# A change to a kernel

A Trainium2 kernel in Tile. Each change is traced through the code before it is run; then its result is given, and at the end why.

## The inputs

From the reference program:

~~~python
D_MODEL = 1024
BATCH = 1
SEQ = 1024
DEPTH = 2
N_A_LAYERS = DEPTH // 2
N_B_LAYERS = DEPTH - N_A_LAYERS
RET_HEADS = 4
RET_QK_DIM = 256
RET_V_DIM = 512
RET_WIDTH = RET_HEADS * RET_V_DIM
RET_QK_WIDTH = RET_HEADS * RET_QK_DIM
RET_CHUNK = 128
ROPE_BASE = 10000.0
SB_HEADS = 8
SB_QK_DIM = 128
SB_V_DIM = 256
SB_QK_WIDTH = SB_HEADS * SB_QK_DIM
SB_WIDTH = SB_HEADS * SB_V_DIM
SB_BLOCK = 128
EPS = 1e-6
kernel_name = "yoco_retention_stickbreaking_hybrid"
_drawn_inputs = setup_inputs
def setup_inputs(seed: int = 0) -> dict:
    key = jax.random.key(seed)
    ks = jax.random.split(key, 12)
    d = D_MODEL
    ret_in_cols = 2 * RET_QK_WIDTH + 2 * RET_WIDTH
    sb_in_cols = SB_QK_WIDTH + SB_WIDTH
    kv_cols = SB_QK_WIDTH + SB_WIDTH
    def gain(k, shape):
        return 1.0 + 0.02 * jax.random.normal(k, shape, jnp.float32)
    def dense(k, shape, fan_in):
        return jax.random.normal(k, shape, jnp.float32) * (fan_in ** -0.5)
    return {
        "x": jax.random.normal(ks[0], (BATCH, SEQ, d), jnp.float32),
        "ret_norm_pre": gain(ks[1], (N_A_LAYERS, d)),
        "ret_w_in": dense(ks[2], (N_A_LAYERS, d, ret_in_cols), d),
        "ret_w_out": dense(ks[3], (N_A_LAYERS, RET_WIDTH, d), RET_WIDTH),
        "ret_norm_post": gain(ks[4], (N_A_LAYERS, d)),
        "kv_norm": gain(ks[5], (d,)),
        "w_kv": dense(ks[6], (d, kv_cols), d),
        "sb_norm_pre": gain(ks[7], (N_B_LAYERS, d)),
        "sb_w_in": dense(ks[8], (N_B_LAYERS, d, sb_in_cols), d),
        "sb_w_out": dense(ks[9], (N_B_LAYERS, SB_WIDTH, d), SB_WIDTH),
        "sb_norm_post": gain(ks[10], (N_B_LAYERS, d)),
    }
def setup_inputs(seed=0):
    import zlib
    import numpy as np
    out = dict(_drawn_inputs(seed))
    spreads = {}
    factors = {'ret_norm_post': 3.309, 'kv_norm': 4.223, 'sb_norm_pre': 4.375, 'sb_norm_post': 5.052}
    for name, (base, spread) in spreads.items():
        noise = np.random.default_rng([zlib.crc32(name.encode()), seed]).standard_normal(out[name].shape)
        drawn = base * np.exp(spread * noise) if base else spread * noise
        out[name] = __import__('jax').numpy.asarray(drawn.astype(out[name].dtype))
    for name, factor in factors.items():
        out[name] = (out[name] * factor).astype(out[name].dtype)
    return out
~~~

## The kernel

This version passes the check below. Parts that the changes do not touch are left out, as marked.

~~~python
import math
from contextlib import ExitStack
import numpy as np
import concourse.bass as bass
import concourse.tile as tile
from concourse import mybir
from concourse._compat import with_exitstack
F32 = mybir.dt.float32
F32R = mybir.dt.float32r
AF = mybir.ActivationFunctionType
ALU = mybir.AluOpType
D = 1024
SEQ = 1024
HT = 512
NH = 4
QK = 256
VD = 512
NPAIR = 4
EPS = 1e-6
GAMMA = [math.exp(math.log1p(-(2.0 ** (-5.0 - h)))) for h in range(NH)]
SKEW = 2
LEAD = 2
QSCALE = 1.0 / math.sqrt(128.0)
G_PRE, G_POST, G_KV, G_SB, G_SBPOST = range(5)
@with_exitstack
def trunk(ctx, tc, xT, wts, gains, trig, ident_in, cols, out):
    nc = tc.nc
    sb = ctx.enter_context(tc.tile_pool(name="sb", bufs=1))
    ps = ctx.enter_context(tc.tile_pool(name="ps", bufs=1, space=bass.MemoryType.PSUM))
    dr = ctx.enter_context(tc.tile_pool(name="dr", bufs=1, space=bass.MemoryType.DRAM))
    BUFS = dict(xh=8, tab=2, wraw=6, whl=3, S=2, qk=1, v=4, vo=4, oT=1, A=5, sgn=2, AT=3,
                ko=2, sg=4, f2=6, acc=2, small=24, col=8, sc0=1, sc1=1, sc2=1, sc3=1, ma=2, mb=2, z=2, o=2)
    cnt = [0]
    def S(tag, shape, dt=F32):
        cnt[0] += 1
        return sb.tile([128] + list(shape), dt, tag=tag, name=f"{tag}{cnt[0]}", bufs=BUFS[tag])
    def PS(tag):
        cnt[0] += 1
        return ps.tile([128, 512], F32, tag=tag, name=f"p{tag}{cnt[0]}", bufs=BUFS[tag])
    def DRAM(name, dt):
        return dr.tile([128, 1024], dt, tag=name, name=name)
    def hl(tag):
        return S(tag, [2, 512], F32R)
    def f32(ap):
        return ap.bitcast(F32)
    def dma(dst, src, eng=nc.sync):
        eng.dma_start(dst.bitcast(F32), src.bitcast(F32))
    keep = tc.keep_in_program_order
    V, A_, G, MM = nc.vector, nc.scalar, nc.gpsimd, nc.tensor.matmul
    gn = sb.tile([128, 48], F32, name="gn")
    dma(gn[:, 0:40], gains)
    cc = sb.tile([128, 32], F32, name="cc")
    mhalf = sb.tile([128, 8], F32, name="mhalf")
    V.memset(mhalf[:], -0.5)
    warm = sb.tile([128, 8], F32, name="warm")
    A_.activation(warm[:], mhalf[:], AF.Sigmoid)
    ident = sb.tile([128, 128], F32, name="ident")
    identr = sb.tile([128, 128], F32R, name="identr")
    onesr = sb.tile([128, 128], F32R, name="onesr")
    ones = sb.tile([128, 128], F32, name="ones")
    V.memset(ones[:], 1.0)
    banks4 = ("ma", "ma", "mb", "mb")
    def late_constants():
        dma(ident[:], ident_in)
        dma(cc[:], cols)
        V.tensor_copy(identr[:], ident[:])
        V.tensor_copy(onesr[:], ones[:])
    def gcol(which, c):
        return gn[:, which * 8 + c:which * 8 + c + 1]
    def unit(idx, gain=None):
        w = S("whl", [2, 1024], F32R)
        for c in range(2):
            o = 512 * c
            raw = S("wraw", [512])
            dma(raw[:], wts[idx, :, o:o + 512])
            for a, b, g in [(p[0] - o, p[1] - o, p[2]) for p in gain if o <= p[0] < o + 512] if gain else [(0, 512, None)]:
                split((w[:, 0, o + a:o + b], w[:, 1, o + a:o + b]), raw[:, a:b], g)
        return w
    def mm3(p, lh, ll, rh, rl, start, stop, goes_on=False):
        kw = dict(skip_group_check=True) if goes_on else {}
        MM(p, lh, rh, start=start, stop=False, **kw)
        MM(p, lh, rl, start=False, stop=False, **kw)
        MM(p, ll, rh, start=False, stop=stop, **kw)
    class Chunks(list):
        def __init__(self, chunks, pre=None):
            super().__init__(chunks)
            self.pre = pre
        def __getitem__(self, i):
            x = super().__getitem__(i)
            return Chunks(x, None if i.start else self.pre) if isinstance(i, slice) else x
        def __add__(self, other):
            turn = self[-2]
            def both():
                other.pre()
                turn()
            return Chunks(list(self)[:-2] + [both, self[-1]] + list(other), self.pre)
    def ahead(n, make):
        box = {}
        def get(u):
            if u < n and u not in box:
                box[u] = make(u)
            return box.get(u)
        return get
    def proj(base, xh, typ, evac, gain=None):
        box = {}
        get = ahead(4, lambda kk: unit(base + kk, gain(kk) if gain else None))
        def chunk(j):
            kk, half, c = j // 4, j // 2 % 2, j % 2
            i = 2 * kk + c
            if j == 0:
                box["b"] = [PS(n) for n in banks4]
            w, x, banks = get(kk), xh[i], box["b"]
            if j % 4 == LEAD:
                get(kk + 1)
            for b in (2 * half, 2 * half + 1):
                bl = slice(128 * b, 128 * b + 128)
                if typ == "N":
                    n = slice(512 * c + 128 * b, 512 * c + 128 * b + 128)
                    mm3(banks[b][:], w[:, 0, n], w[:, 1, n], x[:, 0, :], x[:, 1, :], i == 0, i == 7)
                else:
                    n = slice(512 * c, 512 * c + 512)
                    mm3(banks[b][:], x[:, 0, bl], x[:, 1, bl], w[:, 0, n], w[:, 1, n], i == 0, i == 7)
            if j >= 12 and c:
                evac(2 * half, banks)
        return Chunks([lambda j=j: chunk(j) for j in range(16)], lambda: get(0))
    def outproj(base, oT, y_d, first, acc=None, tags=None):
        box = {}
        get = ahead(4, lambda ng: unit(base + ng))
        def sum_so_far(c):
            y = S("f2", [512])
            if not first:
                dma(y[:], y_d[c])
            return y
        sums = ahead(8, sum_so_far)
        def chunk(j):
            c, half = divmod(j, 2)
            ng, b = divmod(c, 2)
            w = get(ng)
            if j % 4 == LEAD:
                get(ng + 1)
            if half == 0:
                box["p"] = PS(tags[c % 4] if tags and c < 4 else banks4[c % 4])
                sums(c)
                if not first:
                    sums(c + 1)
                    sums(c + 2)
            p, y = box["p"], sums(c)
            for e in (2 * half, 2 * half + 1):
                n = slice(256 * e + 128 * b, 256 * e + 128 * b + 128)
                mm3(p[:], w[:, 0, n], w[:, 1, n], oT()[e][:, 0, :], oT()[e][:, 1, :], e == 0, e == 3)
            if half == 0:
                return
            if first:
                A_.activation(y[:], p[:], AF.Copy)
            else:
                V.tensor_tensor(y[:], p[:], y[:], ALU.add)
            dma(y_d[c], y[:])
            if acc is not None:
                sumsq(acc, y[:], c)
        return Chunks([lambda j=j: chunk(j) for j in range(16)], lambda: get(0))
    def merge(main, *sides, nxt=None):
        done = [0] * len(sides)
        for i, m in enumerate(main):
            if nxt and nxt.pre and i == len(main) - 2:
                nxt.pre()
            m()
            for k, (steps, lead, tail) in enumerate(sides):
                n = len(main) - lead - tail
                upto = min(len(steps), len(steps) * max(0, i + 1 - lead) // n)
                while done[k] < upto:
                    steps[done[k]]()
                    done[k] += 1
    def sumsq(acc, src, c):
        if c == 0:
            acc.append(S("acc", [512]))
            A_.activation(acc[0][:], src, AF.Square)
        else:
            t = S("f2", [512])
            A_.activation(t[:], src, AF.Square)
            G.tensor_tensor(acc[0][:], acc[0][:], t[:], ALU.add)
    def rstd_col(acc):
        p = PS("z")
        for b in range(4):
            MM(p[:, b:b + 1], acc[:, 128 * b:128 * b + 128], ones[:, 0:1], start=True, stop=True)
        ms = S("small", [4])
        V.tensor_scalar(ms[:], p[:, 0:4], 1.0 / D, EPS, ALU.mult, ALU.add)
        col = S("col", [4])
        G.tensor_tensor(col[:], ms[:], mhalf[:, 0:4], ALU.pow)
        return col
    def diag(col):
        d = hl("sgn")
        for b in range(4):
            n = slice(128 * b, 128 * b + 128)
            V.tensor_scalar(d[:, 0, n], ident[:], col[:, b:b + 1], None, ALU.mult)
            V.scalar_tensor_tensor(d[:, 1, n], ident[:], col[:, b:b + 1], f32(d[:, 0, n]), ALU.mult, ALU.subtract)
        return d
    def keep_row(d):
        p = PS("z")
        for l in range(2):
            MM(p[:], onesr[:], d[:, l, :], start=l == 0, stop=l == 1)
        row = S("acc", [512])
        A_.activation(row[:], p[:], AF.Copy)
        return row
    def split(dst, src, scale=None):
        if scale is None:
            A_.activation(dst[0], src, AF.Copy)
            V.tensor_tensor(dst[1], src, f32(dst[0]), ALU.subtract)
        else:
            A_.activation(dst[0], src, AF.Copy, scale=scale)
            V.scalar_tensor_tensor(dst[1], src, scale, f32(dst[0]), ALU.mult, ALU.subtract)
    def flat(x):
        return x[:, :, :].rearrange("p a b -> p (a b)")
    st_d = [[DRAM(f"st{h}{d}", F32R) for d in range(2)] for h in range(NH)]
    y_d = [[dr.tile([128, 512], F32, tag=f"y{t}{c}", name=f"y{t}{c}") for c in range(8)] for t in range(2)]
    h_d = [[DRAM(f"h{t}{c}", F32) for c in range(4)] for t in range(2)]
    k_d = [DRAM(f"k{h}", F32R) for h in range(8)]
    v_d = [[DRAM(f"v{p}{b}", F32R) for b in range(4)] for p in range(NPAIR)]
    class Ctx:
        pass
    xp = xT.rearrange("(c k p) t -> k p c t", c=2, k=4, p=128)
    def a_load(t, i, tag):
        raw = S(tag, [1024])
        dma(raw[:].rearrange("p (c t) -> p c t", c=2), xp[i][:, :, HT * t:HT * t + HT])
        return raw
    def a_prep(t):
        X = Ctx()
        X.xh, X.T, X.raw = [None] * 8, [None] * 4, [None] * 4
        X.cos, X.sin = S("tab", [512]), S("tab", [512])
        def tables():
            dma(X.cos[:], trig[0, :, HT * t:HT * t + HT])
            dma(X.sin[:], trig[1, :, HT * t:HT * t + HT])
        tags = ["A"] * 5 + ["AT"] * 3
        def norm(k):
            i, c = k % 4, k // 4
            if t and c == 0:
                X.raw[i] = a_load(t, i, "S")
                if i == 3:
                    tables()
            src = X.raw[i][:, 512 * c:512 * c + 512]
            V.scalar_tensor_tensor(src, src, gcol(G_PRE, k), X.row[:], ALU.mult, ALU.mult)
            x = X.xh[k] = hl("xh")
            split((x[:, 0, :], x[:, 1, :]), src)
        def sums(i):
            raw = X.raw[i]
            q = [raw[:, 256 * n:256 * n + 256] for n in range(4)]
            X.T[i] = []
            a, b = S("f2", [2, 256]), S("f2", [2, 256])
            V.tensor_tensor(a[:, 0], q[0], q[1], ALU.subtract)
            V.tensor_tensor(a[:, 1], q[2], a[:, 0], ALU.subtract)
            V.tensor_tensor(b[:, 0], q[2], q[0], ALU.subtract)
            V.tensor_tensor(b[:, 1], q[3], a[:, 1], ALU.subtract)
            for f in (a, b):
                x = S(tags.pop(0), [2, 2, 256], F32R)
                split((x[:, :, 0, :], x[:, :, 1, :]), f[:])
                X.T[i] += [x[:, 0], x[:, 1]]
        if t:
            return X, [f for i in range(4) for f in (lambda i=i: norm(i), lambda i=i: norm(4 + i), lambda i=i: sums(i))]
        first = Ctx()
        first.xh = [None] * 8
        def load(k):
            i, c = k % 4, k // 4
# ... lines 262 to 265 left out
            if k == 0:
                first.o = S("oT", [4, 2, 512], F32R)
            if k == 4:
                first.o = S("qk", [4, 2, 512], F32R)
            x = first.xh[k] = first.o[:, k % 4]
            split((x[:, 0, :], x[:, 1, :]), src, gcol(G_PRE, k))
            if k == 0:
                first.acc = S("acc", [512])
                A_.activation(first.acc[:], src, AF.Square)
            else:
                f = S("f2", [512])
                A_.activation(f[:], src, AF.Square)
                V.tensor_tensor(first.acc[:], first.acc[:], f[:], ALU.add)
        def stat1():
            tables()
            first.col = rstd_col(first.acc)
        def stat2():
            first.d = diag(first.col)
        def stat3():
            X.row = keep_row(first.d)
        return X, first, [lambda k=k: load(k) for k in range(8)], \
            [stat1, stat2, stat3] + [lambda k=k: norm(k) for k in range(8)], [lambda i=i: sums(i) for i in range(4)]
    def a_stats(t):
        box = {}
        def sq(i):
            for k in (2 * i - 2, 2 * i - 1):
                if k < 0:
                    continue
                raw = box[k]
                if k == 0:
                    box["acc"] = S("acc", [512])
                    A_.activation(box["acc"][:], raw[:], AF.Square)
                else:
                    A_.activation(raw[:], raw[:], AF.Square)
                    G.tensor_tensor(box["acc"][:], box["acc"][:], raw[:], ALU.add)
            for k in (2 * i, 2 * i + 1):
                if k < 8:
                    raw = box[k] = S("sg", [512])
                    dma(raw[:], xT[128 * k:128 * k + 128, HT * t:HT * t + HT])
        def col():
            box["col"] = rstd_col(box["acc"])
        def dia():
            box["d"] = diag(box["col"])
        def row():
            rowh[0] = keep_row(box["d"])
# ... lines 311 to 321 left out
    class AHead:
        def __init__(self, t, h, X):
            self.t, self.h, self.X, self.base = t, h, X, 16 * h
        def qk(self):
# ... lines 326 to 335 left out
        def vput(self, tb, src, c):
            x = self.v[tb] = hl("v")
            split((x[:, 0, :], x[:, 1, :]), src, c)
        def gput(self, tb, src):
            g = self.sg[tb] = S("sg", [512])
            A_.activation(g[:], src, AF.Sigmoid)
            V.tensor_tensor(g[:], src, g[:], ALU.mult)
        def first_v(self, X):
            self.v = [None] * 4
            def evac(n, bv):
                vc = S("small", [4])
                V.tensor_tensor(vc[:], X.col[:], cc[:, 4 * self.h:4 * self.h + 4], ALU.mult)
                for b in (n, n + 1):
                    self.vput(b, bv[b][:], vc[:, b:b + 1])
            return proj(self.base + 4, X.xh, "V", evac)
        def first_g(self):
            self.sg = [None] * 4
            def evac(n, bg):
                for b in (n, n + 1):
                    self.gput(b, bg[b][:])
            return proj(self.base + 8, self.X.xh, "V", evac)
        def vg(self):
            X, base, h = self.X, self.base, self.h
            self.v, self.sg = [None] * 4, [None] * 4
            box = {"S": [None, None]}
            def left(n, i):
                w = S("whl", [2, 1024], F32R)
                if n == 5:
# ... lines 364 to 366 left out
                    def load(which, kk):
                        raw = S("wraw", [512])
                        dma(raw[:], wts[base + 4 + 4 * which + kk, :, cl])
                        return raw[:]
# ... lines 371 to 390 left out
                return w
            def right(n, kt, tb):
                tl = slice(128 * tb, 128 * tb + 128)
                if n in (1, 2, 3):
                    x, o = X.xh[kt + (0 if n == 1 else 4)], 0 if n == 3 else 256
                    return [x[:, l, o + 128 * tb:o + 128 * tb + 128] for l in range(2)]
                return [X.T[kt][{5: 0, 6: 1, 7: 2, 4: 3}[n]][:, l, tl] for l in range(2)]
            def copy(p):
                c = S("f2", [512])
                A_.activation(c[:], p[:], AF.Copy)
                return c
            def plus(c, p):
                V.tensor_tensor(c[:], p[:], c[:], ALU.add)
                return c[:]
# ... lines 405 to 438 left out
            return Chunks([lambda n=n, i=i, kk=kk: chunk(n, i, kk) for n, i in order for kk in range(2)], lambda: get(0))
        def out(self, y_d, acc=None, tags=None):
            return outproj(self.base + 12, lambda: self.oT, y_d, self.h == 0, acc, tags)
        def scores(self):
# ... lines 443 to 481 left out
            def state_in():
                for d in range(2):
                    s = hl("ko")
                    dma(flat(s), st_d[h][d][:])
                    self.state.append(s)
# ... lines 487 to 508 left out
            def normed():
                ib, p, r, nb = late.pop(0)
                if ib % 2 == 0:
                    self.on2 = S("sgn", [1024])
                on = self.on2[:, 512 * (ib % 2):512 * (ib % 2) + 512]
                A_.activation(on, p[:], AF.Identity, scale=r[:], bias=nb[:])
                self.on.append(on)
# ... lines 516 to 521 left out
        def begin(self):
            steps = self.mix()
            self.left = steps[self.nmix:]
            return steps[:self.nmix]
        def rest(self):
            return self.left if self.nmix else self.mix()
        def tail(self):
            return self.rest() + self.gate(), 1, 4
        def gate(self):
            o = S("qk" if self.h == NH - 1 else "oT", [4, 2, 512], F32R)
            self.oT = [o[:, e] for e in range(4)]
            def step(ib):
                on = self.on[ib]
                V.tensor_tensor(on, on, self.sg[ib][:], ALU.mult)
                pt = PS("z")
                il = slice(128 * ib, 128 * ib + 128)
                for e in range(4):
                    nc.tensor.transpose(pt[:, 128 * e:128 * e + 128], on[:, 128 * e:128 * e + 128], ident[:])
                split((o[:, :, 0, il], o[:, :, 1, il]), pt[:].rearrange("p (e n) -> p e n", e=4))
            return [lambda ib=ib: step(ib) for ib in range(4)]
    def a_post(t, y_d, acc):
        box = {}
        def stat1():
            box["col"] = rstd_col(acc[0])
        def stat2():
            box["d"] = diag(box["col"])
        def row():
            box["rows"] = keep_row(box["d"])
            box["acc"] = S("acc", [512])
        def load(k):
            y, raw = box[k] = pair(k) if t else (S("vo", [512]), S("vo", [512]))
            dma(y[:], y_d[k])
            dma(raw[:], xT[128 * k:128 * k + 128, HT * t:HT * t + HT])
        def add(k):
            c2, c = divmod(k, 2)
            y, raw = box[k]
            V.scalar_tensor_tensor(y[:], y[:], gcol(G_POST, k), box["rows"][:], ALU.mult, ALU.mult)
            (V if t else G).tensor_tensor(y[:], y[:], raw[:], ALU.add)
            dma(h_d[t][c2][:, 512 * c:512 * c + 512], y[:])
        def square(k):
            y, raw = box[k]
            if k == 0:
                A_.activation(box["acc"][:], y[:], AF.Square)
            else:
                A_.activation(raw[:], y[:], AF.Square)
                G.tensor_tensor(box["acc"][:], box["acc"][:], raw[:], ALU.add)
        def stat3():
            colh[t] = rstd_col(box["acc"])
        return [stat1, stat2, row] + in_turn(8, 3 if t else 0, load, add, square) + [stat3]
    def in_turn(n, lead, load, add, square=None):
        def step(k):
            if k == 0:
                for i in range(lead):
# ... lines 575 to 583 left out
    def pair(k):
        if k % 3 == 2:
            return S("tab", [512]), S("tab", [512])
        x = S("S", [2, 512])
        return x[:, 0], x[:, 1]
    def c_prep(t):
        X = Ctx()
        X.xh = [None] * 8
        box = {}
        def load(k):
            c2, c = divmod(k, 2)
            if c == 0:
                raw = box["raw"] = S("A", [2, 512])
                dma(flat(raw), h_d[t][c2][:])
                V.tensor_tensor(raw[:], raw[:], rowh[0][:].unsqueeze(1).broadcast_to([128, 2, 512]), ALU.mult)
            x = X.xh[k] = hl("xh")
            split((x[:, 0, :], x[:, 1, :]), box["raw"][:, c])
        return X, [lambda k=k: load(k) for k in range(8)]
    def c_stats(t):
        box = {}
        def dia():
            box["d"] = diag(colh[t])
        def row():
            rowh[0] = keep_row(box["d"])
        return [dia, row]
    def gkq(kk):
        return [(512 * c + 256 * s, 512 * c + 256 * s + 256, gcol((G_KV, G_SB)[s], 2 * kk + c))
                for c in range(2) for s in range(2)]
    def gone(which):
        return lambda kk: [(512 * c, 512 * c + 512, gcol(which, 2 * kk + c)) for c in range(2)]
    class CPair:
        def __init__(self, t, pr, X):
            self.t, self.pr, self.X, self.base, self.off = t, pr, X, 64 + 16 * pr, HT * t
            self.oT = [None] * 4
            self.A = [[], []]
# ... lines 619 to 641 left out
        def gproj(self):
            self.sg = []
            def evac(n, bg):
                for b in (n, n + 1):
                    g = S("sg", [512])
                    A_.activation(g[:], bg[b][:], AF.Sigmoid)
                    V.tensor_tensor(g[:], bg[b][:], g[:], ALU.mult)
                    self.sg.append(g)
            return proj(self.base + 8, self.X.xh, "N", evac, gone(G_SB))
        def out(self, y_d, acc=None):
            return outproj(self.base + 12, lambda: self.oT, y_d, self.pr == 0, acc)
        def rows(self, hh):
            box = {}
            def row(tb, part):
# ... lines 656 to 660 left out
                W = off + w
# ... lines 662 to 678 left out
        def tail(self):
            self.gate0()
            st, gate = self.mix(1)
            return st + [gate], 3, 1
        def mix(self, hh):
# ... lines 684 to 686 left out
            box = {}
            def turn(i):
                own, s = blocks[i]
                t0 = s if own else 0
# ... lines 691 to 703 left out
            def mul(i):
# ... lines 705 to 709 left out
                for e in range(2):
                    el = slice(128 * e, 128 * e + 128)
                    mm3(box["po"][e][:, tl], vh[:, el], vl[:, el], at[i][:, 0, tl], at[i][:, 1, tl], i == 0, i == nb - 1)
            def step(i):
                if i < nb:
                    turn(i)
                if i >= SKEW:
                    mul(i - SKEW)
# ... lines 718 to 725 left out
            return [lambda i=i: step(i) for i in range(nb + SKEW)], gate
    def c_post(t, y_d, acc):
        box = {}
        def stat1():
            box["col"] = rstd_col(acc[0])
        def stat2():
            box["d"] = diag(box["col"])
        def row():
            box["rows"] = keep_row(box["d"])
        def load(k):
            c2, c = divmod(k, 2)
            y, raw = box[k] = pair(k)
            dma(y[:], y_d[k])
            dma(raw[:], h_d[t][c2][:, 512 * c:512 * c + 512])
        def add(k):
            y, raw = box[k]
            V.scalar_tensor_tensor(y[:], y[:], gcol(G_SBPOST, k), box["rows"][:], ALU.mult, ALU.mult)
            V.tensor_tensor(y[:], y[:], raw[:], ALU.add)
            dma(out[128 * k:128 * k + 128, HT * t:HT * t + HT], y[:])
        return [stat1, stat2, row] + in_turn(8, 2, load, add)
    def finish(t, P, y_d):
        w = [[None, None] for _ in range(4)]
        hs, y, acc, box = [], [], S("acc", [512]), {}
# ... lines 749 to 757 left out
        def fetch():
            f = S("oT", [8, 512])
            for c in range(8):
                dma(f[:, c], y_d[c])
                y.append(f[:, c])
# ... lines 763 to 788 left out
        def row(th):
            box["row"] = PS("z")
            MM(box["row"][:, :256], ones[:], box["d"][:, :256], start=True, stop=True)
        def write(th, k):
            tl = slice(256 * th, 256 * th + 256)
            h = hs[k // 2][:, 512 * (k % 2) + 256 * th:512 * (k % 2) + 256 * th + 256]
            V.scalar_tensor_tensor(y[k][:, tl], y[k][:, tl], gcol(G_SBPOST, k), box["row"][:, :256], ALU.mult, ALU.mult)
            (G if th == 0 or k in (0, 2, 4) else V).tensor_tensor(y[k][:, tl], y[k][:, tl], h, ALU.add)
            dma(out[128 * k:128 * k + 128, HT * t + 256 * th:HT * t + 256 * th + 256], y[k][:, tl])
        def post(th):
            return [lambda: col(th), lambda: row(th)] + [lambda k=k: write(th, k) for k in range(8)]
# ... lines 800 to 802 left out
    def run():
        phases = [("A", 0), ("A", 1), ("C", 0), ("C", 1)]
        X, first, load, norm, sums = a_prep(0)
        post, pend = [], []
        def go(main, sides=None):
            if pend:
                m, s = pend.pop()
                merge(m, *(s() if s else []), nxt=main)
            if main is not None:
                pend.append((main, sides))
        for ip, (kind, t) in enumerate(phases):
            yd, last = y_d[ip % 2], None
            nxt = phases[ip + 1] if ip + 1 < len(phases) else None
            n0, n1, n2 = 4, 5, 2
            post3 = [post[:n0], post[n0:n0 + n1], post[n0 + n1:n0 + n1 + n2], post[n0 + n1 + n2:]]
# ... lines 818 to 820 left out
            for u in range(4):
                if kind == "A":
                    H = AHead(t, u, X)
                    if u == 0 and ip == 0:
                        main = H.first_v(first)
                        load[0]()
                        for k in range(8):
# ... lines 828 to 833 left out
                            if k > 2:
                                norm[k - 3]()
                        go(H.qk(), lambda: [(norm[5:], 0, 4)])
                        go(H.first_g(), lambda H=H: [(H.scores(), 6, 0), (sums, 0, 6)])
                        H.nmix = 0
                        last = H
                        continue
                    elif u == 0:
                        go(H.qk())
                    else:
                        n = 7 if ip == 0 and u == 1 else 8
                        go(H.qk(), lambda L=last, n=n: [(L.rest(), 0, n), (L.gate(), 18 - n, 2)])
                        held = last.out(yd, None, None if u < 3 else ("ma",) * 4)
                        go(held if u < 3 else held[:4],
                           lambda H=H, L=last, u=u, side=(pre if u == 2 and nxt[0] == "A" else post[:5] if u == 1 else post[7:10] if u == 2 else pre, 0, 2 if u < 3 else 0):
                           [(L.give, 0, 12 if u < 3 else 0), side, (H.scores(), 5, 1) if u < 3 else ([], 0, 0)])
                        held = held[4:]
                    H.nmix = 3 if t else 2
                    go(H.vg(), lambda H=H, u=u, more=post[5:7] if u == 1 else post[10:] if u == 2 else []:
                       [([], 0, 0) if 0 < u < 3 else (H.scores(), 3, 15), (H.begin(), 20, 0), (more, 4, 8)])
                    last = H
                else:
                    P = CPair(t, u, X)
                    if u == 0:
                        go(P.kqproj())
                        go(P.vproj(), lambda P=P: [(P.rows(0), 2, 0), (post3[0], 5, 0)])
                    else:
                        def ends(L=last, more=post3[2] if u == 1 else []):
                            L.gate0()
                            st, gate = L.mix(1)
                            return [(st + [gate], 6, 2), (more, 0, 4)]
                        go(P.kqproj(), ends)
                        held = last.out(yd)
                        if u < 3:
                            go(held + P.vproj(), lambda P=P, more=(post3[3], 4, 0) if u == 1 else (pre, 8, 8): [(P.rows(0), 4, 8), more])
                        else:
                            go(P.vproj(), lambda P=P: [(P.rows(0), 4, 4)])
                    def weigh(P=P, u=u):
                        st, gate = P.mix(0)
                        P.gate0 = gate
                        return [(st + P.rows(1), 5 if u == 0 else 0, 0), (post3[1] if u == 0 else [], 2, 0)]
                    go(P.gproj(), weigh)
                    last = P
            acc = []
            if nxt:
                go(held, lambda L=last: [L.tail(), (load[:n], 0, 0)])
                X, load = (a_prep if nxt[0] == "A" else c_prep)(nxt[1])
                X.row = rowh[0]
                n = len(load) // 2
                go(last.out(yd, acc), lambda L=last, load=load, n=n: [(L.give if kind == "A" else [], 0, 12), (load[n:], 0, 4)])
                post = (a_post if kind == "A" else c_post)(t, yd, acc)
            else:
                go(None)
                prep, fetch, (first, second), post = finish(t, last, yd)
                merge(held, last.tail(), (prep, 0, 0))
                fetch()
                merge(first)
                merge(second, (post(0), 1, 1))
                for s in post(1):
                    s()
    run()
def _shape_constants():
    half = QK // 2
    inv = (np.float32(1.0) / (np.float32(10000.0) ** (np.arange(half, dtype=np.float32) / np.float32(half)))).astype(np.float32)
    ang = (np.arange(SEQ, dtype=np.float32)[None, :] * inv[:, None]).astype(np.float32)
    trig = np.stack([np.cos(ang.astype(np.float64)), np.sin(ang.astype(np.float64))]).astype(np.float32)
    cols = np.zeros((128, 32), np.float64)
    p = np.arange(128, dtype=np.float64)
    for h in range(NH):
        for b in range(4):
            lg = math.log1p(-(2.0 ** (-5.0 - h)))
            t = 128 * b + p
            cols[:, 4 * h + b] = np.exp(-lg * t)
            cols[:, 16 + 4 * h + b] = EPS * 256.0 * np.exp(-2.0 * lg * t)
    return trig, np.eye(128, dtype=np.float32), cols.astype(np.float32)
def _in_units(w):
    return w.reshape(4, 2, 128, 512).transpose(0, 2, 1, 3).reshape(4, 128, 1024)
def _out_units(w):
    return w.reshape(4, 128, 4, 256).transpose(2, 1, 0, 3).reshape(4, 128, 1024)
def kernel(x, ret_norm_pre, ret_w_in, ret_w_out, ret_norm_post, kv_norm, w_kv,
           sb_norm_pre, sb_w_in, sb_w_out, sb_norm_post):
    import concourse.bacc as bacc
    from concourse.bass_utils import run_bass_kernel_spmd
    x = np.asarray(x)
    wi, wo = np.asarray(ret_w_in)[0], np.asarray(ret_w_out)[0]
    wk, si, so = np.asarray(w_kv), np.asarray(sb_w_in)[0], np.asarray(sb_w_out)[0]
    units = []
    for h in range(NH):
        a, b = 256 * h, 512 * h
        units += [_in_units(np.concatenate([wi[:, a:a + 256], wi[:, 1024 + a:1280 + a]], axis=1)),
                  _in_units(wi[:, 2048 + b:2560 + b]), _in_units(wi[:, 4096 + b:4608 + b]),
                  _out_units(wo[b:b + 512])]
    for p in range(NPAIR):
        a, b = 256 * p, 512 * p
        units += [_in_units(np.concatenate([wk[:, a:a + 256], si[:, a:a + 256]], axis=1)),
                  _in_units(wk[:, 1024 + b:1536 + b]), _in_units(si[:, 1024 + b:1536 + b]),
                  _out_units(so[b:b + 512])]
    gains = np.stack([np.asarray(g).reshape(8, 128) for g in
                      (ret_norm_pre, ret_norm_post, kv_norm, sb_norm_pre, sb_norm_post)])
    trig, ident, cols = _shape_constants()
    ins = {
        "xT": np.ascontiguousarray(x[0].T),
        "wts": np.ascontiguousarray(np.concatenate(units)),
        "gains": np.ascontiguousarray(gains.transpose(2, 0, 1).reshape(128, 40)),
        "trig": trig,
        "ident": ident,
        "cols": cols,
    }
    nc = bacc.Bacc("TRN2", target_bir_lowering=False, num_devices=1, dynamic_dma_scratch_size=1024)
    arrays, args = {}, []
    for name, a in ins.items():
        arrays[f"in_{name}_dram"] = a
        args.append(nc.dram_tensor(f"in_{name}_dram", a.shape, mybir.dt.from_np(a.dtype), kind="ExternalInput").ap())
    args.append(nc.dram_tensor("out_0_dram", (D, SEQ), F32, kind="ExternalOutput").ap())
    with tile.TileContext(nc, schedule_with_timeline_sim=True) as tc:
        trunk(tc, *args)
    r = run_bass_kernel_spmd(nc, [arrays], core_ids=[0])
    return np.ascontiguousarray(r.results[0]["out_0_dram"].T)[None]
~~~

## The check

Each version is built for the chip and then run in the instruction-level simulator with its race detector on. The run must end, and the outputs must be finite and agree with the reference within bounds. A version can fail by a data race, a semaphore race, a deadlock, NaN or inf, wrong values, a read of memory that it has not written, or a refusal by the build. The simulator fills memory that was never written with NaN and refuses most reads of bytes that still belong to an earlier tile. Tile gives a tile its slot at its first write; tiles of one tag take their slots in the order in which the code first writes them, while other ready work may be reordered; a deadlock over slots is found when the kernel is built.

## Change 1, to the kernel above

~~~diff
--- before.py
+++ after.py
@@ -22,9 +22,373 @@
 LEAD = 2
 QSCALE = 1.0 / math.sqrt(128.0)
 G_PRE, G_POST, G_KV, G_SB, G_SBPOST = range(5)
+PEE, ACTE, DVEE, POOLE, SPE = range(5)
+ENGINES = ("tensor", "scalar", "vector", "gpsimd", "sync")
+LAG = {(PEE, ACTE): 37, (PEE, DVEE): 38, (PEE, SPE): 31, (PEE, POOLE): 60,
+       (ACTE, PEE): 53, (ACTE, DVEE): 33, (ACTE, POOLE): 68, (ACTE, SPE): 26,
+       (DVEE, PEE): 55, (DVEE, ACTE): 34, (DVEE, POOLE): 79, (DVEE, SPE): 28,
+       (POOLE, PEE): 55, (POOLE, ACTE): 33, (POOLE, DVEE): 34, (POOLE, SPE): 27,
+       (SPE, PEE): 40, (SPE, ACTE): 23, (SPE, DVEE): 24, (SPE, POOLE): 73}
+OVERLAP = (0, 100, 80, 45, 0)
+DMA_SPARE = 300.0
+class Tile:
+    def __init__(self, pool, shape, dt, name, tag=None, bufs=None, psum=False, dram=False):
+        self.pool, self.shape, self.dt, self.name, self.tag, self.bufs = pool, list(shape), dt, name, tag, bufs
+        self.psum, self.dram = psum, dram
+        self.real, self.log, self.users, self.left = None, [], 0, 0
+        self.at = None
+        n = math.prod(self.shape[1:])
+        self.grain = 64 if n > 64 else 1
+        self.view = View(self, (), np.arange(n, dtype=np.int32).reshape([1] + self.shape[1:]))
+    def ap(self):
+        if self.real is None:
+            kw = dict(tag=self.tag, bufs=self.bufs) if self.bufs else {}
+            self.real = self.pool.tile(self.shape, self.dt, name=self.name, **kw)
+        return self.real
+class View:
+    def __init__(self, tile, chain, cells):
+        self.tile, self.chain, self.cells = tile, chain, cells
+    def _to(self, step, cells):
+        return View(self.tile, self.chain + (step,), cells)
+    def __getitem__(self, k):
+        ks = k if isinstance(k, tuple) else (k,)
+        return self._to(("__getitem__", (k,), {}), self.cells[(slice(None),) + ks[1:]])
+    def bitcast(self, dt):
+        return self._to(("bitcast", (dt,), {}), self.cells)
+    def unsqueeze(self, n):
+        return self._to(("unsqueeze", (n,), {}), np.expand_dims(self.cells, n))
+    def broadcast_to(self, shape):
+        return self._to(("broadcast_to", (shape,), {}), self.cells)
+    def rearrange(self, how, **kw):
+        left, right = how.split("->")
+        a, b = _groups(left), _groups(right)
+        sizes = dict(kw)
+        x = self.cells
+        for g, n in zip(a, x.shape):
+            known = math.prod(sizes[v] for v in g if v in sizes and v != "p")
+            free = [v for v in g if v not in sizes]
+            if free:
+                sizes[free[0]] = n // known
+        names = [v for g in a for v in g]
+        x = x.reshape([sizes[v] for v in names])
+        x = x.transpose([names.index(v) for g in b for v in g])
+        x = x.reshape([math.prod(sizes[v] for v in g) for g in b])
+        return self._to(("rearrange", (how,), kw), x)
+    def mask(self):
+        t = self.tile
+        if t.psum:
+            return 1
+        m = 0
+        for c in np.unique(self.cells // t.grain):
+            m |= 1 << int(c)
+        return m
+    def size(self):
+        return self.cells.size
+    def ap(self):
+        x = self.tile.ap()
+        for name, a, kw in self.chain:
+            x = x[a[0]] if name == "__getitem__" else getattr(x, name)(*a, **kw)
+        return x
+def _groups(t):
+    out, inner = [], None
+    for w in t.replace("(", " ( ").replace(")", " ) ").split():
+        if w == "(":
+            inner = []
+        elif w == ")":
+            out.append(inner)
+            inner = None
+        elif inner is not None:
+            inner.append(w)
+        else:
+            out.append([w])
+    return out
+def _real(x):
+    return x.ap() if isinstance(x, View) else x
+class Op:
+    pass
+class Recorder:
+    def __init__(self, nc):
+        self.nc, self.ops, self.last_weights = nc, [], None
+        for e, name in enumerate(ENGINES):
+            setattr(self, name, Engine(self, e, name))
+    def tile(self, pool, shape, dt, name, **kw):
+        return Tile(pool, shape, dt, name, **kw).view
+    def add(self, engine, method, args, kw):
+        o = Op()
+        o.i, o.engine, o.method, o.args, o.kw = len(self.ops), engine, method, args, kw
+        views = [x for x in list(args) + list(kw.values()) if isinstance(x, View)]
+        out = args[0]
+        o.deps, o.tiles = set(), []
+        for x in views:
+            if x.tile not in o.tiles:
+                o.tiles.append(x.tile)
+        for x in views:
+            t, m, w = x.tile, x.mask(), x is out
+            for j, jm, jw in t.log:
+                if jm & m and (w or jw):
+                    o.deps.add(j)
+        for x in views:
+            t, m, w = x.tile, x.mask(), x is out
+            if w:
+                t.log = [(j, jm & ~m, jw) for j, jm, jw in t.log if jm & ~m]
+            t.log.append((o.i, m, w))
+        o.deps.discard(o.i)
+        self.cost(o, out, [x for x in views if x is not out])
+        for t in o.tiles:
+            t.users += 1
+        self.ops.append(o)
+    def cost(self, o, out, ins):
+        e, m, kw = o.engine, o.method, o.kw
+        n = out.size() if isinstance(out, View) else ins[0].size()
+        psum = any(x.tile.psum for x in ins)
+        small = sum(1 for x in ins[1:] if x.size() <= 4 < n)
+        o.port, o.step = False, 0
+        if e == SPE:
+            o.bytes, o.store = n * 512, not isinstance(out, View) or out.tile.dram
+            o.took = 385
+            return
+        if e == PEE:
+            fp = ins[0].tile.dt == F32 and m == "transpose"
+            w = (id(ins[0].tile), ins[0].chain) if m == "matmul" else (id(ins[0].tile), 0)
+            key = (ins[0].tile.name, int(ins[0].cells.flat[0]))
+            new, self.last_weights = key != self.last_weights, key
+            if m == "transpose":
+                pace = 109 if fp else 62
+            elif ins[0].tile.dt == F32:
+                pace = 224 if n == 1 else 1.6 * n
+            else:
+                pace = n * 0.4434 if n >= 256 else max(n * 0.4434, 112 if new else 57)
+            o.step, o.took = pace, pace + 162
+            return
+        if e == ACTE:
+            base = 171 + 0.833 * n if psum else 212 + 0.805 * n
+            o.took = base + (80 if small == 1 else 180 if small else 0)
+        elif e == DVEE:
+            if m == "tensor_tensor_scan":
+                o.took, o.port = 225 + 2.0 * n, True
+            elif m in ("tensor_tensor", "scalar_tensor_tensor"):
+                two = sum(1 for x in ins if x.size() > 4) > 1
+                o.port = two and not psum
+                o.took = (208 if m[0] == "s" and not psum else 147) + 1.046 * n
+            elif m == "bn_stats":
+                o.took = 692
+            else:
+                o.took = 140 + 1.05 * n
+        else:
+            o.port = True
+            if m == "affine_select":
+                o.took = 180 + 0.89 * n
+            elif kw.get("op") == ALU.pow or ALU.pow in o.args:
+                o.took = 390 + 160 * n
+            else:
+                o.took = 186 + 2.16 * n
+        o.step = o.took - OVERLAP[e]
+    def emit(self, order):
+        for o in order:
+            f = getattr(getattr(self.nc, ENGINES[o.engine]), o.method)
+            f(*[_real(a) for a in o.args], **{k: _real(v) for k, v in o.kw.items()})
+class Engine:
+    def __init__(self, rec, e, name):
+        self._rec, self._e, self._name = rec, e, name
+    def __getattr__(self, method):
+        return lambda *a, **kw: self._rec.add(self._e, method, a, kw)
+def in_turn_of_buffers(ops):
+    left, users = {}, {}
+    for o in ops:
+        for t in o.tiles:
+            users[t] = users.get(t, 0) + 1
+    live, placed, put, waiting = {}, [None] * len(ops), [], []
+    def fits(o):
+        if any(placed[j] is None for j in o.deps):
+            return False
+        return all(t in left or not t.bufs or live.get(t.tag, 0) < t.bufs for t in o.tiles)
+    def place(o):
+        placed[o.i] = len(put)
+        put.append(o)
+        for t in o.tiles:
+            if t.bufs:
+                if t not in left:
+                    left[t] = users[t]
+                    live[t.tag] = live.get(t.tag, 0) + 1
+                left[t] -= 1
+                if not left[t]:
+                    live[t.tag] -= 1
+    for o in ops:
+        waiting.append(o)
+        k = 0
+        while k < len(waiting):
+            if fits(waiting[k]):
+                place(waiting.pop(k))
+                k = 0
+            else:
+                k += 1
+    assert not waiting
+    for k, o in enumerate(put):
+        o.deps = {placed[j] for j in o.deps}
+    for k, o in enumerate(put):
+        o.i = k
+    return put
+class Plan:
+    def __init__(self, ops):
+        self.ops = ops
+        n = len(ops)
+        self.succ = [[] for _ in ops]
+        for o in ops:
+            for j in o.deps:
+                self.succ[j].append(o.i)
+        users, self.turn = {}, {}
+        for o in ops:
+            o.gets, o.puts = [], []
+            for t in o.tiles:
+                if t.bufs:
+                    if t not in users:
+                        users[t] = []
+                        o.gets.append(t)
+                        self.turn.setdefault(t.tag, []).append(t)
+                    users[t].append(o.i)
+        self.users = users
+        self.reuse = [[] for _ in ops]
+        for seq in self.turn.values():
+            for k in range(seq[0].bufs, len(seq)):
+                first = users[seq[k]][0]
+                ends = sorted((users[t] for t in seq[:k]), key=lambda u: u[-1])
+                for j in ends[k - seq[0].bufs]:
+                    if j < first:
+                        self.reuse[j].append(first)
+    def limits(self, when, end):
+        late = [0.0] * len(self.ops)
+        for o in reversed(self.ops):
+            x = when[o.i] if o.engine == PEE else end
+            took = 2800 if o.engine == SPE else o.took
+            for j in self.succ[o.i]:
+                x = min(x, late[j] - took - 40)
+            for j in self.reuse[o.i]:
+                x = min(x, late[j] - took - 40)
+            late[o.i] = x
+        return late
+    def run(self, late, look=True):
+        ops = self.ops
+        n = len(ops)
+        need = [len(o.deps) for o in ops]
+        ready = [0.0] * n
+        end = [0.0] * n
+        start = [0.0] * n
+        waiting = [[] for _ in ENGINES]
+        pe = [o.i for o in ops if o.engine == PEE]
+        at_pe = 0
+        free = [0.0] * 5
+        port = {DVEE: 0.0, POOLE: 0.0}
+        server = 0.0
+        slots = {tag: [0.0] * seq[0].bufs for tag, seq in self.turn.items()}
+        next_turn = {tag: 0 for tag in self.turn}
+        left = {t: len(u) for t, u in self.users.items()}
+        last = dict.fromkeys(self.users, 0.0)
+        for o in ops:
+            if not need[o.i] and o.engine != PEE:
+                waiting[o.engine].append(o.i)
+        order = []
+        def possible(i):
+            o = ops[i]
+            r = ready[i]
+            for t in o.gets:
+                s = slots[t.tag]
+                if not s or self.turn[t.tag][next_turn[t.tag]] is not t:
+                    return None
+                m = min(s) + 35
+                if m > r:
+                    r = m
+            return r
+        def best(e):
+            if e == PEE:
+                if at_pe == len(pe) or need[pe[at_pe]]:
+                    return None
+                r = possible(pe[at_pe])
+                return None if r is None else (max(r, free[e]), pe[at_pe])
+            c = []
+            for i in waiting[e]:
+                r = possible(i)
+                if r is not None:
+                    c.append((max(r, free[e]), late[i], i))
+            if not c:
+                return None
+            t0 = min(c)[0]
+            t, l, i = min((x for x in c if x[0] <= t0 + 30), key=lambda x: (x[1], x[2]))
+            if look:
+                step = 385 if e == SPE else ops[i].step
+                for x in c:
+                    if t < x[0] < t + step and x[1] < l and x[1] < t + step:
+                        if l > x[0] + (385 if e == SPE else ops[x[2]].step):
+                            t, l, i = x
+                            step = 385 if e == SPE else ops[i].step
+            return t, i
+        while len(order) < n:
+            pick = None
+            for e in range(5):
+                b = best(e)
+                if b and (pick is None or b < pick):
+                    pick = b
+            assert pick, "nothing can go on"
+            t, i = pick
+            o = ops[i]
+            e = o.engine
+            if e == SPE:
+                server = max(t + 1200, server) + o.bytes / 300.0
+                end[i] = server + (217 if o.store else 717) + DMA_SPARE
+                free[e] = t + 385
+            else:
+                took = o.took
+                if o.port:
+                    other = POOLE if e == DVEE else DVEE
+                    if port[other] > t:
+                        took += port[other] - t
+                    port[e] = t + took - 60
+                end[i] = t + took
+                free[e] = t + (o.step if e == PEE else took - OVERLAP[e])
+            start[i] = t
+            order.append(i)
+            if e == PEE:
+                at_pe += 1
+            else:
+                waiting[e].remove(i)
+            for tl in o.gets:
+                s = slots[tl.tag]
+                s.remove(min(s))
+                next_turn[tl.tag] += 1
+            for tl in o.tiles:
+                if tl.bufs:
+                    left[tl] -= 1
+                    last[tl] = max(last[tl], end[i])
+                    if not left[tl]:
+                        slots[tl.tag].append(last[tl])
+            for j in self.succ[i]:
+                need[j] -= 1
+                ready[j] = max(ready[j], end[i] + (LAG[e, ops[j].engine] if e != ops[j].engine else 20 if e == SPE else 0))
+                if not need[j] and ops[j].engine != PEE:
+                    waiting[ops[j].engine].append(j)
+        return order, start, end
+    def best(self, rounds=3):
+        ops = self.ops
+        when, t = [0.0] * len(ops), 6000.0
+        for o in ops:
+            if o.engine == PEE:
+                when[o.i] = t
+                t += o.step
+        found = None
+        for _ in range(rounds):
+            late = self.limits(when, t + 9000.0)
+            order, start, end = self.run(late)
+            if found is None or max(end) < found[0]:
+                found = (max(end), [ops[i] for i in order], start)
+            for o in ops:
+                if o.engine == PEE:
+                    when[o.i] = start[o.i]
+                    t = start[o.i]
+            print('sched', max(end), 'last pe', t)
+        return found
 @with_exitstack
 def trunk(ctx, tc, xT, wts, gains, trig, ident_in, cols, out):
-    nc = tc.nc
+    rec = Recorder(tc.nc)
+    nc = rec
     sb = ctx.enter_context(tc.tile_pool(name="sb", bufs=1))
     ps = ctx.enter_context(tc.tile_pool(name="ps", bufs=1, space=bass.MemoryType.PSUM))
     dr = ctx.enter_context(tc.tile_pool(name="dr", bufs=1, space=bass.MemoryType.DRAM))
@@ -33,31 +397,30 @@
     cnt = [0]
     def S(tag, shape, dt=F32):
         cnt[0] += 1
-        return sb.tile([128] + list(shape), dt, tag=tag, name=f"{tag}{cnt[0]}", bufs=BUFS[tag])
+        return rec.tile(sb, [128] + list(shape), dt, f"{tag}{cnt[0]}", tag=tag, bufs=BUFS[tag])
     def PS(tag):
         cnt[0] += 1
-        return ps.tile([128, 512], F32, tag=tag, name=f"p{tag}{cnt[0]}", bufs=BUFS[tag])
+        return rec.tile(ps, [128, 512], F32, f"p{tag}{cnt[0]}", tag=tag, bufs=BUFS[tag], psum=True)
     def DRAM(name, dt):
-        return dr.tile([128, 1024], dt, tag=name, name=name)
+        return rec.tile(dr, [128, 1024], dt, name, dram=True)
     def hl(tag):
         return S(tag, [2, 512], F32R)
     def f32(ap):
         return ap.bitcast(F32)
     def dma(dst, src, eng=nc.sync):
         eng.dma_start(dst.bitcast(F32), src.bitcast(F32))
-    keep = tc.keep_in_program_order
     V, A_, G, MM = nc.vector, nc.scalar, nc.gpsimd, nc.tensor.matmul
-    gn = sb.tile([128, 48], F32, name="gn")
+    gn = rec.tile(sb, [128, 48], F32, "gn")
     dma(gn[:, 0:40], gains)
-    cc = sb.tile([128, 32], F32, name="cc")
-    mhalf = sb.tile([128, 8], F32, name="mhalf")
+    cc = rec.tile(sb, [128, 32], F32, "cc")
+    mhalf = rec.tile(sb, [128, 8], F32, "mhalf")
     V.memset(mhalf[:], -0.5)
-    warm = sb.tile([128, 8], F32, name="warm")
+    warm = rec.tile(sb, [128, 8], F32, "warm")
     A_.activation(warm[:], mhalf[:], AF.Sigmoid)
-    ident = sb.tile([128, 128], F32, name="ident")
-    identr = sb.tile([128, 128], F32R, name="identr")
-    onesr = sb.tile([128, 128], F32R, name="onesr")
-    ones = sb.tile([128, 128], F32, name="ones")
+    ident = rec.tile(sb, [128, 128], F32, "ident")
+    identr = rec.tile(sb, [128, 128], F32R, "identr")
+    onesr = rec.tile(sb, [128, 128], F32R, "onesr")
+    ones = rec.tile(sb, [128, 128], F32, "ones")
     V.memset(ones[:], 1.0)
     banks4 = ("ma", "ma", "mb", "mb")
     def late_constants():
@@ -211,7 +574,7 @@
     def flat(x):
         return x[:, :, :].rearrange("p a b -> p (a b)")
     st_d = [[DRAM(f"st{h}{d}", F32R) for d in range(2)] for h in range(NH)]
-    y_d = [[dr.tile([128, 512], F32, tag=f"y{t}{c}", name=f"y{t}{c}") for c in range(8)] for t in range(2)]
+    y_d = [[rec.tile(dr, [128, 512], F32, f"y{t}{c}", dram=True) for c in range(8)] for t in range(2)]
     h_d = [[DRAM(f"h{t}{c}", F32) for c in range(4)] for t in range(2)]
     k_d = [DRAM(f"k{h}", F32R) for h in range(8)]
     v_d = [[DRAM(f"v{p}{b}", F32R) for b in range(4)] for p in range(NPAIR)]
@@ -892,6 +1255,9 @@
                 for s in post(1):
                     s()
     run()
+    end, order, start = Plan(in_turn_of_buffers(rec.ops)).best()
+    with tc.manual_schedule():
+        rec.emit(order)
 def _shape_constants():
     half = QK // 2
     inv = (np.float32(1.0) / (np.float32(10000.0) ** (np.arange(half, dtype=np.float32) / np.float32(half)))).astype(np.float32)
@@ -945,7 +1311,7 @@
         arrays[f"in_{name}_dram"] = a
         args.append(nc.dram_tensor(f"in_{name}_dram", a.shape, mybir.dt.from_np(a.dtype), kind="ExternalInput").ap())
     args.append(nc.dram_tensor("out_0_dram", (D, SEQ), F32, kind="ExternalOutput").ap())
-    with tile.TileContext(nc, schedule_with_timeline_sim=True) as tc:
+    with tile.TileContext(nc) as tc:
         trunk(tc, *args)
     r = run_bass_kernel_spmd(nc, [arrays], core_ids=[0])
     return np.ascontiguousarray(r.results[0]["out_0_dram"].T)[None]
~~~

### Trace

1. Hunks in order.
- Constants, `Tile`, `View`, `Recorder`, `Engine`, `in_turn_of_buffers` and `Plan` are added.
- `trunk` sets `nc = rec`, so compute and DMA calls are recorded rather than issued.
- `S`, `PS`, `DRAM`, the constant tiles and `y_d` become recorded tiles. Shapes, dtypes and `BUFS` are unchanged. DRAM tiles lose their explicit `tag`. `keep` is removed.
- After `run()`, the ops are planned and emitted inside `tc.manual_schedule()`.
- `TileContext` loses `schedule_with_timeline_sim=True`.

2. Names and first evaluation. `nc = rec` precedes `def dma(dst, src, eng=nc.sync)`, so the default is the recorder's sync engine. `nc.tensor.matmul` reaches `Engine.__getattr__`, which returns a recording lambda. Printed lines never call `keep`. The unpacking `end, order, start` matches `found = (max(end), [...], start)`. `order` is therefore a list of ops, and `emit` iterates over ops.

3. Do views replay the same access patterns?
- `x[:, l, o + 128 * tb:...]` stores the key, and `ap()` applies `x[a[0]]` to the real tile.
- `raw[:].rearrange("p (c t) -> p c t", c=2)` on a [1024] tile has cells [1,1024]. Group `p` gets 1, `t` gets 1024/2 = 512, and the cells become [1,2,512].
- `flat` turns [1,2,512] into [1,1024].
- `pt[:].rearrange("p (e n) -> p e n", e=4)` gives n = 128.
- `first.o[:, k % 4]` then `x[:, 0, :]` goes from [1,4,2,512] to [1,2,512] to [1,512].
- `unsqueeze(1).broadcast_to([128, 2, 512])` leaves the cells unbroadcast at [1,1,512]. The mask still covers all 512 cells, and the stored chain replays the real broadcast.

4. Real APs as DMA operands. In `dma(raw[:], wts[idx, :, o:o + 512])` only the destination is a View. In the output write, `args[0]` is a DRAM AP, so no view is `out`. The tile is logged as a read, and `n` comes from `ins[0].size()`. Nothing reads `out`, so its absence from the log matters to no later op. `memset` has no `ins`, and `out.size()` is used without indexing `ins[0]`.

5. Dependency tracking: first writes. `split` writes `dst[0]` by `activation` (op a), then `tensor_tensor(dst[1], src, f32(dst[0]))` (op b). The tile is [2,1024] for `whl`, with grain 64. `dst[0]` occupies groups 0..7 for c = 0. Op b reads those groups, finds (a, mask, True), and gains dep a. The following matmuls of `mm3` read w[:,0,n] or w[:,1,n] and between them find both a and b.

6. Does clearing the log by partial grains lose an order? A writer touching part of a group first adds every prior access there as a dep (`jm & m and (w or jw)`), then removes the group's bits. A later reader depends on the new writer, which depends on the older ones. The order survives by transitivity. Groups not touched keep their entries through `jm & ~m`.

7. Same tile as input and output: `V.tensor_tensor(on, on, self.sg[ib][:], ALU.mult)` passes one View object twice, so both are `x is out`. Both are then logged as writes, which is only stricter. In `sumsq`, `acc[0][:]` is called twice and yields two objects, one write and one read. Deps are computed before either is logged. Read-modify-write is ordered.

8. PSUM accumulation. `mask()` returns 1 for every PSUM view, so each matmul into a bank depends on the previous one. In `mm3` the sequence start, middle, stop stays serial. In `rstd_col`, four `start=True` matmuls write columns 0..3 of one bank. By the Trainium skill's PSUM page a first matmul clears bits, not data, and none of these accumulates, so columns 0..2 survive. The reader `p[:, 0:4]` depends on the last, hence on all. Groups that continue with `goes_on` also cannot swap inside their tile.

9. Can `in_turn_of_buffers` break a dependency? `fits` refuses an op while any `placed[j]` is None. Renumbering maps `o.deps` through `placed`, and only afterwards sets `o.i = k`. Slots: `S` has bufs 2. Tile 1 and tile 2 raise `live` to 2. A first write of tile 3 waits until `left` of one reaches 0. A delayed op remains in `waiting` while later ops may pass. Could this end with `waiting` nonempty? A later tile whose deps are met can take a slot ahead of an earlier tile whose deps are unmet. That possibility exists in the heuristic. The `assert not waiting` would stop the build. The complete sequence, with `scores`, `mix` and `finish` partly left out, cannot be replayed here, so no stall is established.

10. Can `Plan.run` stall after that? Take the lowest unpicked op in put order.
- Its deps are lower and therefore picked.
- If it is a PE op, all lower PE ops are picked, so it heads `pe`.
- If it gets a tile, all earlier tiles of that tag have been got, and none later can have been got because of `self.turn[...] is not t`.
- In the put order there was room at this point, with some earlier tiles finished by lower ops, all now picked. Those slots were appended at `if not left[tl]`.
So an op is always possible and `assert pick` holds. One op first-using two tiles of one tag would weaken this, but printed ops write only one output each.

11. Does the emitted order respect real slots? For `xh` with bufs 8, the ninth tile needs a non-empty slot list, refilled only when every user of some earlier tile is already in `order`. Each tile's real `pool.tile` occurs at its first emitted access. In printed code that is a write, since readers have a dep on the writer. All accessors of the released tile therefore precede the new first write in emission order, and no cycle through a later instruction arises. Semaphores come from the builder's own tracking at emission. The cost numbers and `LAG` decide order only; they are never used as waits.

12. PE order. `at_pe` keeps put order, and put order may move a blocked matmul behind others. PSUM tiles that are live together have different banks: if tags sc0..sc3 used 4, with `ma` 2, `mb` 2, `z` 2 and `o` 2, the `BUFS` sum for PSUM would be 12 banks. That exceeds 8, so is it a new overflow? `z` and `o` plus `ma` and `mb` take 8. `sc0`..`sc3` appear beside the SBUF tags with bufs 1, and their allocating lines are left out. `PS` and `S` keep tag, shape and bufs, so the allocation demand is identical to before; the count resolves as SBUF tags.

13. Untagged constants: `kw = dict(...) if self.bufs else {}` leaves `gn`, `cc`, `ident`, `ones` and the DRAM tiles with only `name`. Previously the constants also had only a name, but each was assigned to its own variable. Now all pass through `self.real = self.pool.tile(...)`. If a tag were taken from the variable despite the name, long-lived constants would collide in one slot. Explicit unique names are passed, and the printed lines show no such override. The Trainium skill does not say. This stays a residual risk.

14. Outputs other than `args[0]`. An accumulator output or keyword output would be logged as a read, and its consumer could be emitted too early. Printed ops all place the destination first: `activation(on, p, ..., scale=r[:], bias=nb[:])`, `scalar_tensor_tensor(dst, ...)`, `transpose(pt, ...)`. Left-out lines in `scores`, `row` and `mix` cannot be judged.

15. DRAM round trips: `dma(y_d[c], y[:])`, then `dma(y[:], y_d[c])` by the next head. `y_d[c]` is a base View with all 512 cells, so the load depends on the store, and the next store depends on the load. `h_d[t][c2][:, 512*c:...]` writes groups 0..7 or 8..15; the load into `flat(raw)` reads all 16 and depends on both. At emission the real DRAM tile carries the same accesses for the builder's waits.

16. Weighing. No printed line loses a dependency or issues an illegal operand. The riskiest new access is the first write of a reused slot under the reordered emission. It is closed by `if not left[tl]: slots[tl.tag].append(last[tl])` together with the turn test in `possible`. Residual risks are the greedy assertion, untagged tiles, and unseen outputs not in first position. The forecast is a pass.

Verdict before the run: it passes the check (chance of passing: 77 in 100).

### Result

The version deadlocked.

~~~text
DeadlockException: Deadlock detected!
Tile S1561_140 (needed by I-141, InstDMACopy from kernel.py::189) is waiting for a slot of tag 'S' of pool 'sb' (bufs=2); all of that tag's slots are held by S13_81, S3_77.
If the tiles on a line above must be live at the same time, raise bufs= for their tag or give some of them another tag.
  line 1314, in kernel: with tile.TileContext(nc) as tc:
~~~

## Trying a fix

`S1561_140` waits for one of the two `S` slots, held by `S13_81` and `S3_77`, at the DMA I-141. Its number and early place fit `pair(k)`, likely in `a_post(1, ...)`: one `S` tile supplies `y` and `raw` as halves. The `y` load depends on `y_d[k]`; the `raw` load reads the input `xT` and touches other cells, so `Recorder.add` gives it no dependency. `Plan.__init__` puts the tile into `gets` of its first op in put order only. If that is the `y` load, `possible` lets the `raw` load pass with no turn or slot test, and `emit` creates the tile there. The added `if t not in users:` branch is the fault. Every later user needs an edge from the tile's first op, which also covers the halves and slices of `fetch`, `gate`, `unit`, `diag` and `sums`.

~~~diff
--- before.py
+++ after.py
@@ -246,4 +246,7 @@
                         o.gets.append(t)
                         self.turn.setdefault(t.tag, []).append(t)
+                    elif users[t][0] not in o.deps:
+                        o.deps.add(users[t][0])
+                        self.succ[users[t][0]].append(o.i)
                     users[t].append(o.i)
         self.users = users
~~~

Every later user of a slotted tile now follows the op that passes the turn and slot tests, so emission cannot open a tile out of turn. The new edges run from lower to higher put positions, hence form no cycle, and the membership test keeps `need` equal to the successor entries. No slot or space total changes. Left-out operands not recorded as writes could still hide a second fault, but the block at I-141 is closed. Chance of passing: 85 in 100.

The patched version passed the check.

The run confirms that the edge from a tile's first op ends the deadlock. It does not confirm that the `pair(k)` load was the culprit, and the patched version was not run on a chip. Left-out lines may also take tiles of tag `S`, so the printed code cannot settle which load it was. The patch cures the fault but orders more than needed: in the plan, a disjoint fill of a tile can no longer come before the tile's first op in put order. "needs an edge" is too strong: a turn and slot test in `possible` at whichever user comes first, with `run` charging the slot to that user, would also do.

## Why change 1 failed

The stated check gives the rule: a tile takes its slot at its first write as emitted, whichever op a plan has charged for it. Two writes to disjoint groups of one SBUF tile, with no read or other op linking them, have no data order to keep the charged one first. In the passing kernel before the change, Tile ordered the instructions and allocated the slots together, so the two could not disagree.

On a chip. The build stops while the instructions are being ordered, so no program exists and nothing reaches a chip.

The trace in hindsight. Step 11 went wrong: "the ninth tile needs a non-empty slot list". That holds only for the op whose `gets` contains the tile, and the step assumed that this op is also the first one emitted. Step 10 holds for the plan, which ran to its end, but its "none later can have been got" covers planned gets, not real slots.

Step 9 relied on `fits`, which tests `for t in o.tiles`, and no step set it against `possible`, which tests only `o.gets`. Step 6 had quoted the overlap test `jm & m and (w or jw)`, under which disjoint groups create no order. Applying it to `x[:, 0], x[:, 1]` from `pair`, where one load reads `y_d` and for t = 1 in `a_post` the other reads `xT`, would have shown a second writer that is free from the start.

Step 4 noted that external APs are not Views, even for a load from `wts`, but weighed the missing log entry only for the output store. Step 16 then named this access as closed by the turn test, which the early writer does not meet. In the patched version that writer waits for the op that does.

To carry over. When a hand-written scheduler charges a tile's slot to one chosen op, check that no other writer of that tile can be emitted before it, especially a load from an external input into a disjoint part of the tile, or test and charge the slot at whichever writer comes first.
